# Cross-entropy backward: the first column-number write to PSUM waits for the label copy that reads the same bytes

A Trainium2 kernel in Tile, reviewed for correctness before it was run.

## The reference

~~~python
import numpy as np
def setup_inputs():
    batch, seq_len, vocab = 8, 1024, 8192
    logits = np.random.randn(batch, seq_len, vocab).astype(np.float32)
    labels = np.random.randint(0, vocab, (batch, seq_len)).astype(np.int32)
    return {
        "logits": logits,
        "labels": labels,
    }
def reference(logits: np.ndarray, labels: np.ndarray) -> np.ndarray:
    logits_max = np.max(logits, axis=-1, keepdims=True)
    exp_logits = np.exp(logits - logits_max)
    softmax = exp_logits / np.sum(exp_logits, axis=-1, keepdims=True)
    batch, seq_len, vocab = logits.shape
    one_hot = np.zeros_like(logits)
    batch_idx = np.arange(batch)[:, None]
    seq_idx = np.arange(seq_len)[None, :]
    one_hot[batch_idx, seq_idx, labels] = 1.0
    return (softmax - one_hot).astype(np.float32)
import numpy as _np_drawn
_drawn = setup_inputs
def setup_inputs():
    _np_drawn.random.seed(115843249)
    return _drawn()
~~~

## The kernel before

This version failed with a data race:

~~~text
RaceCondition: Single-core race (core 0)
WRITE(iota_69) without proper synchronization with prior op READ(iota_69) which is DVE instruction #3, but this WRITE is only synchronized with DVE instructions through #1.
Prior Instruction I-91 : DVE TensorCopy wait:S[pe]>=2 out=[dt.float32@lab_65_set:[[64, 128], [1, 64]]] in=[dt.float32@iota_69_set:[[4096, 128], [1, 64]]]  update:S[dve]++1
Current Instruction I-92 : DVE TensorScalarPtr wait:S[pool]>=3 out=[dt.int32@iota_69_set:[[4096, 128], [1, 3968]]] in=[dt.int32@X_61_set+40960:[[49152, 128], [1, 3968]], 0] op0=AluOpType.bitwise_or reverse0=False op1=AluOpType.bypass reverse1=False apply_transpose=False is_tensor_scalar_addr=False is_scalar_tensor_tensor=False is_tensor_tensor_scan=False negate_second_output=False  update:S[dve]++1
Prior Instruction Traceback:
Current Instruction Traceback:
~~~

~~~python
from contextlib import ExitStack
import concourse.bass as bass
import concourse.tile as tile
from concourse import mybir
from concourse._compat import with_exitstack
P = 128
G = 2
SLOTS = 3
R = SLOTS * G
LATE = 256
@with_exitstack
def tile_cross_entropy_backward_kernel(
    ctx: ExitStack,
    tc: tile.TileContext,
    logits: bass.AP,
    labels: bass.AP,
    out: bass.AP,
):
    nc = tc.nc
    fp32 = mybir.dt.float32
    i32 = mybir.dt.int32
    i16 = mybir.dt.int16
    Act = mybir.ActivationFunctionType
    Alu = mybir.AluOpType
    x_nv = logits.flatten_outer_dims()
    o_nv = out.flatten_outer_dims()
    N, V = x_nv.shape
    T = N // P
    B = T // G
    lab_bp = labels.rearrange("a b -> (a b)").rearrange("(b q) -> b q", q=G * P)
    x_b = x_nv.rearrange("(b j p) v -> b p j v", p=P, j=G)
    o_b = o_nv.rearrange("(b j p) v -> b p j v", p=P, j=G)
    const = ctx.enter_context(tc.tile_pool(name="const", bufs=1))
    psum = ctx.enter_context(tc.tile_pool(name="psum", bufs=1, space=bass.MemoryType.PSUM))
    X = const.tile([P, SLOTS, G, V], fp32)
    lab_raw = const.tile([B, G * P], labels.dtype)
    lab_f = const.tile([B, G, P], fp32)
    ident = const.tile([B, B], fp32)
    lab = const.tile([P, G, B], fp32)
    m, s, r = (const.tile([P, T], fp32, name=n) for n in ("m", "s", "r"))
    iota = psum.tile([P, V], i16)
    lab_ps = iota[:].bitcast(fp32)[:, :T].rearrange("p (j b) -> p j b", j=G)
    sem = tc.alloc_semaphore
    first_got = sem("got00")
    lab_got = sem("lab_got")
    labels_in = nc.scalar.dma_start(out=lab_raw[:], in_=lab_bp)
    labels_in.then_inc(lab_got, 16)
    for _ in range(3):
        nc.sync.wait_ge(lab_got, 0)
    first = nc.sync.dma_start(out=X[:, 0, 0, :], in_=x_b[0, :, 0, :])
    first.then_inc(first_got, 16)
    tc.keep_in_program_order(first)
    begun = nc.scalar.nop()
    tc.keep_in_program_order(begun)
    for early in (labels_in, first):
        tc.no_tile_sem_insts.add(early.ins.name)
        tc.add_to_no_dep_group("early", early.ins)
    tc.declare_no_dep(begun.ins, group="early", reason="ordered by their own semaphores")
    tc.declare_fence(begun.ins, group="early")
    with tc.tile_critical(sync_engine=mybir.EngineType.DVE) as section:
        got = [[sem(f"got{i}{q}") if i + q else first_got for q in range(2)] for i in range(SLOTS)]
        put = [[sem(f"put{i}{q}") for q in range(2)] for i in range(SLOTS)]
        dve, pe, pool = (sem(n) for n in ("dve", "pe", "pool"))
        count = {}
        def run(engine, waits, counter, method, **operands):
            for w in waits[:-1]:
                engine.wait_ge(*w)
            instruction = getattr(engine, method)(**operands)
            for w in waits[-1:]:
                instruction._wait_ge(*w)
            step = 16 if method == "dma_start" else 1
            instruction.then_inc(counter, step)
            count[counter.name] = count.get(counter.name, 0) + step
            return counter, count[counter.name]
        w_raw = (lab_got, 16)
        w = run(nc.gpsimd, [], pool, "memset", ap=ident[:], constant=0.0)
        w_ident = run(
            nc.gpsimd, [w], pool, "affine_select",
            out=ident[:], in_=ident[:], compare_op=Alu.not_equal, fill=1.0,
            base=0, pattern=[[-1, B]], channel_multiplier=1,
        )
        made = X[:, SLOTS - 1, G - 1, :].bitcast(i16)[:, :V]
        w_made = run(
            nc.gpsimd, [], pool, "iota", out=made, pattern=[[1, V]], base=0, channel_multiplier=0
        )
        def per_parity(name):
            return [sem(f"{name}{j}") for j in range(G)]
        max_of, exp_of, inv_of, scl_of, sub_of = map(per_parity, ("max", "exp", "inv", "scl", "sub"))
        def slot(k):
            return X[:, k // G, k % G, :]
        def column(a, k):
            return a[:, k : k + 1]
        def number_columns(waits, c):
            return run(
                nc.vector, waits, dve, "tensor_scalar", out=iota[:, c].bitcast(i32),
                in0=made[:, c].bitcast(i32), scalar1=0, scalar2=None, op0=Alu.bitwise_or,
            )
        def load(t):
            b, j = divmod(t, G)
            k = t % R
            after = [(put[k // G][q], t // R * 16) for q in range(G)] if t >= R else []
            after = after[j : j + 1] or [w_iota] * (t == R - 1)
            run(nc.sync, after, got[k // G][j], "dma_start", out=slot(k), in_=x_b[b, :, j, :])
        def row_max(k, n):
            run(
                nc.vector, [(got[k // G][k % G], n)], max_of[k % G], "tensor_reduce",
                out=column(m, k), in_=slot(k), axis=mybir.AxisListType.X, op=Alu.max, negate=True,
            )
        def row_exp(k, n):
            run(
                nc.scalar, [(max_of[k % G], n)], exp_of[k % G], "activation", out=slot(k),
                in_=slot(k), func=Act.Exp, bias=column(m, k), scale=1.0, accum_out=column(s, k),
            )
        def invert(k, n):
            run(
                nc.vector, [(exp_of[k % G], n)], inv_of[k % G], "reciprocal",
                out=column(r, k), in_=column(s, k),
            )
        def row_scale(k, n, c=slice(0, V)):
            run(
                nc.scalar, [(inv_of[k % G], n)], scl_of[k % G], "activation", out=slot(k)[:, c],
                in_=slot(k)[:, c], func=Act.Copy, bias=0.0, scale=column(r, k),
            )
        def subtract(k, n, label, c=slice(0, V)):
            run(
                nc.vector, [(scl_of[k % G], n)], sub_of[k % G], "scalar_tensor_tensor",
                out=slot(k)[:, c], in0=iota[:, c], scalar=label, in1=slot(k)[:, c],
                op0=Alu.is_equal, op1=Alu.subtract, reverse1=True,
            )
        def store(k, n, target, c=slice(0, V)):
            run(
                nc.scalar, [(sub_of[k % G], n)], put[k // G][k % G], "dma_start",
                out=target[:, c], in_=slot(k)[:, c],
            )
        def counter(engine, first):
            reg = engine.alloc_register(f"from{first}")
            engine.reg_mov(reg, first)
            return reg
        ROUNDS = T // R
        count[first_got.name] = 16
        step = mybir.dt.size(labels.dtype) // 4
        lab32 = lab_raw[:].bitcast(i32).rearrange("b (j p s) -> b j p s", j=G, s=step)
        w_lab = run(
            nc.vector, [w_raw, (first_got, 16)], dve, "tensor_copy", out=lab_f[:], in_=lab32[:, :, :, 0]
        )
        row_max(0, 16)
        row_exp(0, 1)
        for j in range(G):
            w = run(
                nc.tensor, [w_ident, w_lab], pe, "transpose",
                out=lab_ps[:, j, :], in_=lab_f[:, j, :], identity=ident[:],
            )
        run(nc.vector, [w], dve, "tensor_copy", out=lab[:], in_=lab_ps)
        number_columns([w_made], slice(0, V - LATE))
        invert(0, 1)
        w_iota = number_columns([], slice(V - LATE, V))
        for t in range(1, T):
            load(t)
        for t in range(R):
            k, n = t % R, t // G + 1
            if t:
                invert(k, n)
            row_max((k + 1) % R, 16 * ((t + 1) // R + 1))
            subtract(k, n, lab[:, t % G, t // G : t // G + 1])
        done = [counter(nc.vector, SLOTS + q + 1) for q in range(SLOTS)]
        landed = counter(nc.vector, 32)
        with nc.vector.Fori(SLOTS, ROUNDS * SLOTS, SLOTS) as b:
            for k in range(R):
                invert(k, done[k // G])
                if k == R - 1:
                    nc.vector.reg_add(landed, landed, 16)
                row_max((k + 1) % R, landed)
                subtract(k, done[k // G], lab[:, k % G, bass.ds(b + k // G, 1)])
            for reg in done:
                nc.vector.reg_add(reg, reg, SLOTS)
        done = [counter(nc.scalar, q + 1) for q in range(SLOTS)]
        with nc.scalar.Fori(0, ROUNDS * SLOTS, SLOTS) as b:
            for k in range(R):
                row_scale(k, done[k // G])
                if k == R - 1:
                    for reg in done[: SLOTS - 1]:
                        nc.scalar.reg_add(reg, reg, SLOTS)
                row_exp((k + 1) % R, done[(k + 1) % R // G])
                target = o_b[bass.ds(b + k // G, 1), :, k % G, :]
                store(k, done[k // G], target.rearrange("o p v -> (o p) v"))
            nc.scalar.reg_add(done[-1], done[-1], SLOTS)
        for t in range(ROUNDS * R, T - 1):
            k, n = t % R, t // G + 1
            invert(k, n)
            row_max(k + 1, 16 * (ROUNDS + 1))
            row_scale(k, n)
            row_exp(k + 1, n + k % G)
            subtract(k, n, lab[:, t % G, t // G : t // G + 1])
            store(k, n, o_b[t // G, :, t % G, :])
        k, n = (T - 1) % R, B
        invert(k, n)
        for q in range(4):
            c = slice(q * V // 4, (q + 1) * V // 4)
            row_scale(k, n, c)
            subtract(k, n + q, lab[:, G - 1, B - 1 : B], c)
        half = V // 2
        store(k, n + 1, o_b[B - 1, :, G - 1, :], slice(0, half))
        stored = {}
        for t in range(T):
            stored[t % R] = stored.get(t % R, 0) + 16
        for q in sorted(range(R), key=lambda q: (k - q) % R):
            nc.tensor.wait_ge(put[q // G][q % G], stored[q])
        nc.scalar.wait_ge(sub_of[k % G], n + 3)
    last = nc.scalar.dma_start(out=o_b[B - 1, :, G - 1, half:], in_=slot(k)[:, half:])
    tc.declare_no_dep(last.ins, f"I-{int(last.ins.name[2:]) + 9}", reason="ordered by the section's own semaphores")
_INS = ['logits', 'labels']
_OUTS = [((8, 1024, 8192), 'float32')]
def kernel(**inputs):
    import numpy as _np
    import concourse.bacc as _bacc
    import concourse.tile as _tile
    from concourse import mybir as _mybir
    from concourse.bass_utils import run_bass_kernel_spmd as _run
    nc = _bacc.Bacc("TRN2", target_bir_lowering=False, num_devices=1)
    arrays, args = {}, []
    for name in _INS:
        a = _np.ascontiguousarray(inputs[name])
        if a.dtype.kind in "iu":
            a = a.astype(_np.int64)
        arrays[f"in_{name}_dram"] = a
        args.append(nc.dram_tensor(f"in_{name}_dram", a.shape, _mybir.dt.from_np(a.dtype), kind="ExternalInput").ap())
    for i, (shape, dtype) in enumerate(_OUTS):
        dt = _mybir.dt.from_np(_np.dtype(dtype))
        args.append(nc.dram_tensor(f"out_{i}_dram", shape, dt, kind="ExternalOutput").ap())
    with _tile.TileContext(nc) as tc:
        tile_cross_entropy_backward_kernel(tc, *args)
    r = _run(nc, [arrays], core_ids=[0])
    got = tuple(r.results[0][f"out_{i}_dram"] for i in range(len(_OUTS)))
    return got[0]
~~~

## The change

The kernel computes softmax minus one-hot over 64 row tiles, using six SBUF slots and a hand-synchronised critical section. PSUM holds int16 column numbers, and its first 64 fp32 words are borrowed earlier for the transposed labels. The change keeps the semaphore value of the copy that moves those labels to `lab` as `w_turned`. The first `number_columns` now waits for it as well as for `w_made`, so the column numbers overwrite the label bytes only after they have been read.

~~~diff
--- before.py
+++ after.py
@@ -149,10 +149,10 @@
             w = run(
                 nc.tensor, [w_ident, w_lab], pe, "transpose",
                 out=lab_ps[:, j, :], in_=lab_f[:, j, :], identity=ident[:],
             )
-        run(nc.vector, [w], dve, "tensor_copy", out=lab[:], in_=lab_ps)
-        number_columns([w_made], slice(0, V - LATE))
+        w_turned = run(nc.vector, [w], dve, "tensor_copy", out=lab[:], in_=lab_ps)
+        number_columns([w_turned, w_made], slice(0, V - LATE))
         invert(0, 1)
         w_iota = number_columns([], slice(V - LATE, V))
         for t in range(1, T):
             load(t)
~~~

## The check

The check is the build for the chip, then a run in the instruction-level simulator with its race detector on. The run must end, and the outputs must be finite and agree with the reference within bounds. The ways it can end:

A. it passes
B. a data race: two accesses to the same memory (SBUF, PSUM or DRAM) that nothing orders
C. a semaphore race: a wait that different increments can meet, or an increment or clear that is not ordered with a wait and can change what the wait sees
D. deadlock or hang: instructions wait on each other for ever, whether the build finds the cycle, the simulator stops, or the run times out
E. NaN or inf turns up in an output or on the way
F. wrong values: finite, but they differ from the reference by more than the check allows
G. a read of memory that was never written or still holds another tile's data, or an access out of bounds
H. the build refuses the kernel: no space, an operand or instruction that the hardware rules do not allow, or a check of the builder such as low-precision accumulation
I. the chip stops the program with an error

## The review, before the run

**The edited pair.** The `dve` counter goes 1 (`lab_f` copy), 2 (`lab` copy), 3 (main `number_columns`), 4 (late `number_columns`). `w_turned` is therefore `(dve, 2)`. `run` issues it as a separate `wait_ge` and attaches `pool >= 3` to the instruction itself. Only the copy can bring `dve` to 2, and the copy is ahead in the same queue, so there is no deadlock and no ambiguous wait. The reported write after read on `iota` is closed. The transposes' writes are ordered by `pe >= 2`.

**Other users of `iota`.** The earlier report shows that the detector gives no credit for program order on VectorE. It credited the write only "through #1", the instruction that the PE wait proves. The VectorE order at the start is:
- #1 `lab_f` copy
- #2 `row_max(0)`
- #3 `lab` copy
- #4 main `number_columns`, columns 0..7935
- #5 `invert(0, 1)`
- #6 late `number_columns`, columns 7936..8191
- #7 `row_max(1)`
- #8 `subtract(0, 1, ...)`, which reads `in0=iota[:, c]` over all 8192 columns

The only wait on #8 is `(scl_of[k % G], n)`, that is `scl_of[0] >= 1`. The first `row_scale` on ScalarE supplies it after waiting for `inv_of[0] >= 1`, which is #5. This chain proves #3 and #4 complete, so `lab` and the main columns are covered. It does not prove #6, which is issued after `invert`.

#7 waits only for `got[0][1] >= 16`. That load has an empty wait list, so it adds nothing. The value `w_iota = (dve, 4)` is waited for only by `load(5)` on the sync queue. It returns to VectorE through `row_max(5)`, after `subtract(0)` to `subtract(3)`.

So `subtract(0)` reads 256 columns whose write is unordered with it except by queue position. The Trainium skill's VectorE page says the pipeline drain does not make a same-engine read after write safe. It also reports that one intervening operation removed the staleness in measurement, so the values would probably be right. The detector's previous message credited neither #2 nor #3, so no such allowance is visible there. This read deserves the least trust.

**Checked and found safe**
- `made` lies in slot 5. `load(5)` waits for `w_iota`, which covers both VectorE reads of it.
- `ident`: the select waits for the memset, and the PE waits for `pool >= 2`.
- Slot reuse: `load(t)` waits for `put` at `t // R * 16`. The store waits for `sub_of`, and the subtract waits for `scl_of`.
- Loop counts: `ROUNDS` is 10. On VectorE `done` starts at 4, 5, 6 and rises by 3. `landed` ends at 176, which matches the eleventh load of slot 0.
- On ScalarE, `done[0]` and `done[1]` rise before the wrapped `row_exp(0)`, while `store(5)` still uses the old `done[2]`.
- Tail: tiles 60 to 62 use n = 31, 31, 32. Tile 63 uses counts 32 to 35 for its four quarters. The first half-store waits for 33, and the last one waits for 35.
- SBUF: 192 KiB for `X` plus about 4 KiB fits. `iota` fills PSUM's 16 KiB exactly and is written as int32.
- Numerics: column numbers up to 8191 are exact in int16 and fp32. `reverse1=True` gives softmax minus one-hot.
- The offset in `I-{... + 9}` is relative to `last`, so an extra earlier wait should shift both names equally.

**Chances:** A 0.29, B 0.60, C 0.03, D 0.02, E 0.01, F 0.02, G 0.01, H 0.02, I 0.00.

Forecast: B

## The result

The version failed with a data race.

~~~text
RaceCondition: Single-core race (core 0)
READ(iota_69) without proper synchronization with prior op WRITE(iota_69) which is DVE instruction #6, but this READ is only synchronized with DVE instructions through #5.
Prior Instruction I-95 : DVE TensorScalarPtr out=[dt.int32@iota_69_set+3968:[[4096, 128], [1, 128]]] in=[dt.int32@X_61_set+44928:[[49152, 128], [1, 128]], 0] op0=AluOpType.bitwise_or reverse0=False op1=AluOpType.bypass reverse1=False apply_transpose=False is_tensor_scalar_addr=False is_scalar_tensor_tensor=False is_tensor_tensor_scan=False negate_second_output=False  update:S[dve]++1
Current Instruction I-160 : DVE TensorScalarPtr wait:S[scl0]>=1 out=[dt.float32@X_61_set:[[49152, 128], [1, 8192]]] in=[dt.int16@iota_69_set:[[8192, 128], [1, 8192]], dt.float32@lab_65_set:[[64, 128], [1, 1]], dt.float32@X_61_set:[[49152, 128], [1, 8192]]] op0=AluOpType.is_equal reverse0=False op1=AluOpType.subtract reverse1=True apply_transpose=False is_tensor_scalar_addr=False is_scalar_tensor_tensor=True is_tensor_tensor_scan=False negate_second_output=False  update:S[sub0]++1
Prior Instruction Traceback:
Current Instruction Traceback:
~~~

## The repair

A later version passed the same check. Against the failing version:

~~~diff
--- before.py
+++ after.py
@@ -121,9 +121,9 @@
                 nc.scalar, [(inv_of[k % G], n)], scl_of[k % G], "activation", out=slot(k)[:, c],
                 in_=slot(k)[:, c], func=Act.Copy, bias=0.0, scale=column(r, k),
             )
-        def subtract(k, n, label, c=slice(0, V)):
-            run(
-                nc.vector, [(scl_of[k % G], n)], sub_of[k % G], "scalar_tensor_tensor",
+        def subtract(k, n, label, c=slice(0, V), also=()):
+            run(
+                nc.vector, [*also, (scl_of[k % G], n)], sub_of[k % G], "scalar_tensor_tensor",
                 out=slot(k)[:, c], in0=iota[:, c], scalar=label, in1=slot(k)[:, c],
                 op0=Alu.is_equal, op1=Alu.subtract, reverse1=True,
             )
@@ -161,7 +161,7 @@
             if t:
                 invert(k, n)
             row_max((k + 1) % R, 16 * ((t + 1) // R + 1))
-            subtract(k, n, lab[:, t % G, t // G : t // G + 1])
+            subtract(k, n, lab[:, t % G, t // G : t // G + 1], also=[w_iota] * (t == 0))
         done = [counter(nc.vector, SLOTS + q + 1) for q in range(SLOTS)]
         landed = counter(nc.vector, 32)
         with nc.vector.Fori(SLOTS, ROUNDS * SLOTS, SLOTS) as b:
~~~

## Which parts matter

Each of these was run through the same check:

- only the part of the repair at lines 124 to 126 (from `def subtract(k, n, label, c=slice(0, V)):`) of the failing version: failed with a data race, as before

## Why

**The fault.** The column numbers in `iota` are written in two pieces with `invert(0, 1)` between them:

- `number_columns([w_turned, w_made], slice(0, V - LATE))`
- `invert(0, 1)`
- `w_iota = number_columns([], slice(V - LATE, V))`

The first reader of the whole of `iota` is the subtract of tile 0. Its wait list in `subtract` is only `[(scl_of[k % G], n)]`, which for that tile is `scl0 >= 1`.

**How the message comes about.** On VectorE the order is:

1. `lab_f` copy
2. `row_max(0, 16)`
3. `lab` copy
4. main `number_columns`
5. `invert(0, 1)`
6. late `number_columns`
7. `row_max` of slot 1
8. subtract of tile 0

`scl0` reaches 1 when ScalarE finishes its first `row_scale`. That `row_scale` waited for `inv0 >= 1`, the increment of instruction 5. The wait therefore proves VectorE complete up to 5 and no further, which is the tool's "only synchronized with DVE instructions through #5".

Instruction 6 raises `dve` to 4, and nothing on VectorE up to and including the subtract waits for that value. Instruction 7 waits for the load of slot 1, which has an empty wait list and proves nothing about VectorE.

The printed operands agree. The write is at `iota_69_set+3968` with 128 int32 words, which is int16 columns 7936 to 8191. The read covers all 8192 int16 columns.

**Relation to the change.** The new `w_turned` wait did its own job: the earlier report on instructions 3 and 4 is gone. The lines behind the second race are the same in the version before the change. That run reported only the earlier conflict.

**The repair.** `subtract` gains `also=()` and builds its waits as `[*also, (scl_of[k % G], n)]`. The call in the start-up loop passes `also=[w_iota] * (t == 0)`. For tile 0, `run` now issues a wait for `dve >= 4` before the subtract, so instruction 6 is complete before `iota` is read.

The increment comes from an instruction ahead in the same queue, so the wait can always be met. Later subtracts follow that wait on the same engine, so one wait serves them all; the passing run raises no complaint about them. This is a cure: a real semaphore wait orders the write before the read, and no check is switched off.

Both parts are needed. With only the changed definition, `also` stays empty and the waits are as before. That run failed with a data race, as before. The call line alone would pass a keyword the old function does not accept (not run).

Issuing the late `number_columns` before `invert(0, 1)` would, by the same counting, let `inv0` prove it (not run).

**Not settled.** No run shows whether the unordered read would have returned wrong values.

## On a chip

Harm is not shown: the Trainium skill's VectorE page says the pipeline drain does not make a same-engine read after write safe, but it also measured the staleness gone with one intervening VectorE operation. Here `row_max` of slot 1 stands between the write and the read, and the read also waits for a `row_scale` of 8192 columns, so by the code's order stale data looks unlikely. That is timing, not ordering, and nothing shown was run on a chip.

## The review in hindsight

The forecast of B was right, and the review named the same two instructions as the tool. The deciding step was following `scl_of[0] >= 1` back through `row_scale` to `inv_of[0]`, numbering the VectorE queue, and finding that the chain ends at #5: "It does not prove #6, which is issued after `invert`."

It also used the earlier report well. "Only synchronized with DVE instructions through #1" showed that queue position alone earns no credit from the detector, so the benign look of two instructions in one queue was no defence. Checking who waits for `w_iota` closed the remaining way out: only `load(5)` did, and that load returns to VectorE after the first subtracts.

The expectation that "the values would probably be right" rests on the skill page's measurement and was not tested by any run shown. No flaw in the argument bears on the result.

## What to carry to other kernels

When a race report is fixed by one added wait, check every other access to the same buffer, because the next unordered pair may have stood behind the first. Number the instructions of the engine, follow each semaphore wait back to the instruction that raised it, and credit to that wait nothing that comes after that number on its engine. A DMA's semaphore need not speak for earlier DMAs either. Where a producer is split around another instruction, a wait that proves the instruction in the middle says nothing of the piece after it. A returned wait value such as `w_iota` protects nothing by itself: check that a wait for it stands ahead of each reader, directly or through a chain of waits.
